# A change to a kernel

A Trainium2 kernel in raw Bass. Each change is traced through the code before it is run; then its result is given, and at the end why.

## The inputs

From the reference program:

~~~python
D_MODEL = 2048
BATCH = 1
SEQ = 256
DEPTH = 1
ROPE_THETA = 500000.0
NORM_EPS = 1e-6
BLOCK = 128
MAX_POS_OFFSET = 1024
MLA_HEADS = D_MODEL // 128
MLA_NOPE = 128
MLA_ROPE = 64
MLA_V = 128
MLA_QK = MLA_NOPE + MLA_ROPE
MLA_KV_RANK = D_MODEL // 4
MLA_WIDTH = MLA_HEADS * MLA_V
DIL_GROUPS = ((128, 1), (512, 4), (2048, 16))
DIL_N_GROUPS = 3
DIL_HEADS = D_MODEL // 256
DIL_HEAD_DIM = 128
DIL_ROT = DIL_HEAD_DIM // 4
DIL_WIDTH = DIL_HEADS * DIL_HEAD_DIM
DIL_QKV = 3 * DIL_N_GROUPS * DIL_WIDTH
IN_SIZES = (MLA_HEADS * MLA_QK, MLA_KV_RANK + MLA_ROPE, MLA_WIDTH, DIL_QKV, DIL_WIDTH, D_MODEL, D_MODEL)
IN_SPLITS = (3072, 3648, 5696, 14912, 15936, 17984)
IN_TOTAL = 20032
DEPTH_2 = 2
N_A_LAYERS = DEPTH_2 // 2
N_B_LAYERS = DEPTH_2 - N_A_LAYERS
HEAD_DIM = 128
N_HEADS = D_MODEL // HEAD_DIM
N_KV_A = 4
GROUP_A = N_HEADS // N_KV_A
IDX_HEADS = 16
IDX_DIM = 64
INDEX_TOPK = 256
PLE_DIM = 256
ROPE_THETA_2 = 10000.0
A_BLOCK = 64
B_BLOCK = 128
LN_EPS = 1e-5
def setup_inputs(seed=0):
    out = dict(first_inputs(seed))
    for name, value in second_inputs(seed + 1).items():
        if name != "x":
            out[name + "_2"] = value
    return out
def setup_inputs(seed=0):
    import zlib
    import numpy as np
    out = dict(_drawn_inputs(seed))
    spreads = {}
    factors = {'g_pre': 4.191, 'g_post': 5.315, 'g_kv': 8.0}
    for name, (base, spread) in spreads.items():
        noise = np.random.default_rng([zlib.crc32(name.encode()), seed]).standard_normal(out[name].shape)
        drawn = base * np.exp(spread * noise) if base else spread * noise
        out[name] = __import__('jax').numpy.asarray(drawn.astype(out[name].dtype))
    for name, factor in factors.items():
        out[name] = (out[name] * factor).astype(out[name].dtype)
    return out
~~~

## The kernel

This version passes the check below. Parts that the changes do not touch are left out, as marked.

~~~python
from contextlib import ExitStack
from collections import deque
import numpy as np
import concourse.bass as bass
from concourse import mybir
F32 = mybir.dt.float32
F32R = mybir.dt.float32r
I32 = mybir.dt.int32
ALU = mybir.AluOpType
ACT = mybir.ActivationFunctionType
AX = mybir.AxisListType.X
T = 256
D = 2048
KT = D // 128
NEG = -1e30
EPS = 1e-6
LN_EPS = 1e-5
ALPHA = 4 ** 0.25
INV_2PI = float(np.float32(1.0 / (2.0 * np.pi)))
MAGIC = 12582912.0
PI_A = 6.28125
PI_B = float(np.float32(np.round((2.0 * np.pi - PI_A) * 2.0 ** 22) / 2.0 ** 22))
PI_C = float(np.float32(2.0 * np.pi - PI_A - PI_B))
NRAW = 5
NADA = 4
NSPL = 3
AHEAD = NSPL - 1
R_MLA = (0, 32)
R_DIL = (32, 16)
R_A = (48, 64)
R_IDX = (112, 32)
NFREQ = 144
def inverse_frequencies():
    f = np.float32
    def first(r):
        e = np.arange(0, r, 2, dtype=f) / f(r)
        return (f(1.0) / np.power(f(500000.0), e)).astype(f)
    def second(half):
        e = -np.arange(half, dtype=f) / f(half)
        return np.power(f(10000.0), e).astype(f)
    return np.concatenate([first(64), first(32), second(64), second(32)])[None, :].astype(f)
def mask_table():
    q = np.arange(T)[:, None]
    k = np.arange(T)[None, :]
    rel = q - k
    causal = rel >= 0
    kinds = [causal, causal & (rel <= 128), causal & (rel % 4 == 0), causal & (rel % 16 == 0), rel > 0]
    m = np.stack([np.where(v, 0.0, NEG).astype(np.float32) for v in kinds], axis=0)
    return np.ascontiguousarray(np.concatenate([m[:, 0:128, 0:128], m[:, 128:, :]], axis=2).transpose(1, 0, 2))
Q0, KV0, ZM0, DQ0, ZD0, GM0, GD0 = 0, 3072, 3648, 5696, 14912, 15936, 17984
GATE0 = 10
STARTED = (2, 0, 3, 1, 4, 5, 6, 7, 8, 9, GATE0)
RESIDENT = (0, 1)
PARTIAL = (9, 2, 3, 4, 5, GATE0, 6, 7, 8)
OPENING = 4
OPEN_SLOTS = (*((n, 0) for n in STARTED), (0, 2), (1, 2), (2, 2), (3, 2),
              *((n, k) for k in (4, 6) for n in (2, 3, 0, 1)),
              *((n, k) for n in (4, 5, 6, 7, 8, 9, GATE0) for k in (2, 4, 6)),
              *((n, k) for n in STARTED for k in (8, 10)))
SEGMENTS = {n: ((0, 2), (2, 8), (8, 12)) for n in PARTIAL}
WHOLE = frozenset([*range(OPENING), 6, 9, 12, 15, 18, 21, 27])
SOURCES = {"w_in": ("w_in", 0), "w_ada": ("w_ada", 0), "w_kv_b": ("w_kv_b", 0), "w_mla": ("w_mla_proj", 0),
           "w_dil": ("w_dil_proj", 0), "w_o": ("w_o", 0), "w_a": ("w_in_a_2", 0), "w_oa": ("w_out_a_2", 0),
           "w_qb": ("w_q_b_2", 0), "w_kvb": ("w_kv_b_2", None), "w_ob": ("w_out_b_2", 0),
           "w_ple0": ("w_ple_2", 0), "w_ple1": ("w_ple_2", 1), "w_pg0": ("w_ple_gate_2", 0),
           "w_pg1": ("w_ple_gate_2", 1)}
def weight_plan():
    plan = []
    def plan_chunk(w, c0, n, nkt, k0=0):
        for k in range(k0, k0 + nkt, 2):
            plan.append(("w", w, c0, n, k))
    def plan_gemm(seq):
        for w, c0, n, nkt in seq:
            plan_chunk(w, c0, n, nkt)
    def dil_seq(u):
        seq = []
        for g in range(3):
            for part in range(3):
                seq.append(("w_in", DQ0 + 3072 * part + (g * 8 + 4 * u) * 128, 512, KT))
        seq.append(("w_in", ZD0 + 512 * u, 512, KT))
        return seq
    def mla_seq(m):
        return ([("w_in", ZM0 + 512 * m, 512, KT)] + [("w_in", Q0 + 384 * (2 * m + p), 384, KT) for p in range(2)]
                + [("w_kv_b", 512 * (2 * m + p), 512, 4) for p in range(2)])
    seq = dil_seq(0)
    opened = seq + mla_seq(0)[:1]
    def modulation(j):
        return [("ada", "w_ada", base + 128 * j, 1024, 0) for base in (2048, 0)]
    slots = [("w", "w_in", opened[n][1], 512, k) for n, k in OPEN_SLOTS]
    scale, shift = zip(*(modulation(j) for j in range(KT)))
    plan += [scale[0], shift[0], slots[0], slots[1], scale[1], slots[2], shift[1], slots[3]]
    later = [x for j in range(2, KT) for x in (scale[j], shift[j])]
    due = [*range(4, 16), *range(18, 34, 2), *range(35, 67, 4)]
    for n, slot in enumerate(slots[OPENING:], OPENING):
        plan.append(slot)
        plan += [x for x, at in zip(later, due) if at == n]
    for w, c0, cols, nkt in seq[:3]:
        plan_chunk(w, c0, cols, 4, 12)
    plan_gemm([("w_in", KV0, 288, KT), ("w_in", KV0 + 288, 288, KT)])
    for w, c0, cols, nkt in seq[3:]:
        plan_chunk(w, c0, cols, 4, 12)
    plan_chunk(*opened[GATE0][:3], 4, 12)
    plan_gemm(mla_seq(0)[1:] + mla_seq(1) + dil_seq(1) + mla_seq(2) + mla_seq(3))
    gate_slots = [("gate", "w_ada", 4096 + 512 * c, 512, k) for c in range(4) for k in range(0, KT, 2)]
    for w, c0, nkt in (("w_in", GM0, KT), ("w_in", GD0, KT), ("w_mla", 0, KT), ("w_dil", 0, 8), ("w_o", 0, KT)):
        for c in range(4):
            for k in range(0, nkt, 2):
                plan.append(("w", w, c0 + 512 * c, 512, k))
                if (gate_slots and (c0 == GD0 or (c0 == GM0 and (c == 3 or (c == 2 and k >= 8))) or w == "w_mla")
                        and k % 4 == 2):
                    plan.append(gate_slots.pop(0))
    fills = deque((f"w_ple{layer}", 512 * c, 512, 2) for layer in range(2) for c in range(4))
    plan_gemm([fills.popleft() for _ in range(2)])
    plan_gemm([("w_a", 5120, 384, KT), ("w_a", 5504, 384, KT), ("w_a", 5888, 336, KT), ("w_a", 2048, 512, KT),
               ("w_a", 2560, 512, KT)])
    for c in range(4):
        plan_gemm([("w_a", 3072 + 512 * c, 512, KT), ("w_a", 512 * c, 512, KT)])
    def ple_seq(layer):
        return [(f"w_pg{layer}", 512 * c, 512, KT) for c in range(4)]
    def out_seq(w):
        for k0, n in ((0, 12), (12, 4)):
            for c in range(2):
                plan_chunk(w, 512 * c, 512, n, k0)
        plan_gemm([(w, 512 * c, 512, KT) for c in (2, 3)])
    out_seq("w_oa")
    plan_gemm([fills.popleft() for _ in range(3)])
    plan_gemm(ple_seq(0))
    for c in range(4):
        plan_gemm([("w_qb", 2048 + 512 * c, 512, KT), ("w_qb", 512 * c, 512, KT),
                   ("w_kvb", 512 * c, 512, KT), ("w_kvb", 2048 + 512 * c, 512, KT)])
    out_seq("w_ob")
    plan_gemm(fills)
    plan_gemm(ple_seq(1))
    return plan
def packed_weights(inputs):
    parts = []
    for kind, w, c0, cols, k in weight_plan():
        name, layer = SOURCES[w]
        a = np.asarray(inputs[name])
        a = a if layer is None else a[layer]
        if kind == "ada":
            parts.append(a[:, c0:c0 + 128].T.reshape(-1))
            continue
        parts.append(a[k * 128:(k + 2) * 128, c0:c0 + cols].reshape(2, 128, cols).transpose(1, 0, 2).reshape(-1))
    return np.concatenate(parts)
A0, A1, A2, A3 = 4, 5, 6, 7
BEHIND = {
    69: "d0q0.0", 70: "d0q0.1", 71: "d0k0.0", 72: "d0k0.1", 89: "lat.0", 92: "lat.1 kpe.0 d0q1.0", 93: "lat.2",
    95: "kpe.1 d0q1.1", 96: "kpe.2 d0k1.0", 98: "d0k1.1 d0q2.0", 100: "d0q2.1 d0k2.0", 102: "d0k2.1", 103: "sd.0",
    104: "dil0.0", 105: "sm.0 dil0.1", 107: "dil0.2", 108: "dil0.3", 109: "dil0.4", 110: "dil0.5 dil0.6",
    111: "dil0.7", 112: "dil0.8", 114: "m0q0.0", 115: "dil0.9 m0q0.1", 116: "dil0.10", 117: "dil0.11 dil0.12",
    118: "dil0.13", 119: "dil0.14", 121: "m0q1.0", 122: "dil0.15 m0q1.1", 123: "m0k0.0 dil0.16",
    124: "dil0.17 dil0.18", 125: "m0k1.0 dil0.19", 126: "dil0.20", 127: "dil0.21", 128: "dil0.22", 129: "dil0.23",
    130: "mla0.0", 131: "mla0.1 mla0.2 mla0.3", 132: "mla0.4", 133: "mla0.5", 134: "mla0.6", 135: "mla0.7",
    141: "m1q0.0", 143: "m1q0.1", 149: "m1q1.0", 150: "m1q1.1", 151: "m1k0.0", 153: "m1k1.0", 154: "mla1.0",
    155: "mla1.1 mla1.2 mla1.3", 156: "mla1.4", 157: "mla1.5", 158: "mla1.6 mla1.7", 161: "d1q0.0", 162: "d1q0.1",
    169: "d1k0.0", 170: "d1k0.1", 185: "d1q1.0", 186: "d1q1.1", 193: "d1k1.0", 194: "d1k1.1", 209: "d1q2.0",
    210: "d1q2.1", 217: "d1k2.0", 218: "d1k2.1", 233: "dil1.0", 234: "dil1.1", 235: "dil1.2", 236: "dil1.3",
    237: "dil1.4", 238: "dil1.5 dil1.6", 239: "dil1.7 dil1.8", 240: "dil1.9", 241: "dil1.10", 242: "dil1.11 dil1.12",
    243: "dil1.13", 244: "dil1.14", 245: "dil1.15", 246: "dil1.16", 247: "dil1.17 dil1.18", 248: "dil1.19",
    249: "m2q0.0", 250: "dil1.20", 251: "dil1.21", 252: "dil1.22 m2q0.1", 253: "dil1.23", 257: "m2q1.0",
    258: "m2q1.1", 259: "m2k0.0", 261: "m2k1.0", 262: "mla2.0", 263: "mla2.1 mla2.2 mla2.3", 264: "mla2.4",
    265: "mla2.5", 266: "mla2.6 mla2.7", 277: "m3q0.0", 279: "m3q0.1", 285: "m3q1.0", 286: "m3q1.1", 287: "m3k0.0",
    289: "m3k1.0", 290: "mla3.0", 291: "mla3.1 mla3.2 mla3.3", 292: "mla3.4", 293: "mla3.5", 294: "mla3.6 mla3.7",
    383: "gs.0", 384: "gs.1", 385: "gg.0", 386: "gg.1 gs.2", 387: "gg.2 gs.3", 388: "gg.3", 390: "mx0.0", 391: "mx0.1", 394: "mx1.0 mx1.1",
    398: "mx2.0 mx2.1", 402: "mx3.0 mx3.1", 431: "rt.0", 434: "nx0.2 nx0.3 np0.3", 436: "nx0.4 nx0.5 nx0.6", 437: "nx0.7",
    442: "p3.0", 443: "qi0.0", 445: "qi0.1", 451: "qi1.0", 453: "qi1.1", 459: "qi2.0", 460: "qi2.1 key.0",
    461: "key.1", 462: "key.2", 463: "topk.0", 464: "topk.1", 465: "topk.2", 466: "topk.3", 467: "ka.0",
    470: "ka.1 topk.4", 471: "topk.5", 472: "topk.6", 473: "topk.7", 474: "topk.8 topk.9", 476: "topk.10 topk.11",
    477: "topk.12", 478: "topk.13 topk.14", 479: "topk.15", 480: "topk.16", 481: "topk.17", 482: "topk.18",
    483: "topk.19", 491: "aq0.0", 493: "aq0.1", 494: "att0.0", 495: "att0.1 att0.2", 496: "att0.3", 497: "att0.4",
    498: "att0.5", 499: "att0.6 att0.7", 507: "aq1.0", 509: "aq1.1", 510: "att1.0", 511: "att1.1 att1.2",
    512: "att1.3", 513: "att1.4", 514: "att1.5", 515: "att1.6 att1.7", 523: "aq2.0", 525: "aq2.1", 526: "att2.0",
    527: "att2.1 att2.2", 528: "att2.3", 529: "att2.4", 530: "att2.5", 531: "att2.6 att2.7", 539: "aq3.0",
    542: "aq3.1", 543: "att3.0", 544: "att3.1 att3.2", 545: "att3.3", 546: "att3.4", 547: "att3.5",
    548: "att3.6 att3.7", 572: "nx1.0 nx1.1 np1.2", 573: "nx1.2", 574: "nx1.3 np1.3", 575: "nx1.4",
    576: "nx1.5 nx1.6 nx1.7", 583: "xr0.0", 591: "xr1.0", 599: "xr2.0", 622: "bq0.0", 630: "bk0.0", 638: "st0.0",
    639: "st0.1 st0.2", 641: "st0.3", 642: "st0.4", 644: "st0.5", 645: "st0.6", 647: "st0.7", 648: "st0.8",
    649: "st0.9", 650: "st0.10 st0.11", 654: "bq1.0", 662: "bk1.0", 670: "st1.0", 671: "st1.1 st1.2", 672: "st1.3",
    673: "st1.4", 675: "st1.5", 676: "st1.6", 678: "st1.7", 679: "st1.8", 680: "st1.9", 681: "st1.10 st1.11",
    686: "bq2.0", 694: "bk2.0", 702: "st2.0", 703: "st2.1 st2.2", 704: "st2.3", 705: "st2.4", 707: "st2.5",
    708: "st2.6", 710: "st2.7", 711: "st2.8", 712: "st2.9", 713: "st2.10 st2.11", 718: "bq3.0", 726: "bk3.0",
    730: "st3.0", 731: "st3.1 st3.2", 733: "st3.3", 734: "st3.4", 736: "st3.5", 738: "st3.6", 739: "st3.7",
    741: "st3.8", 742: "st3.9", 743: "st3.10 st3.11", 767: "nx2.0 nx2.1 np2.2", 768: "nx2.2", 769: "nx2.3 np2.3",
    770: "nx2.4", 771: "nx2.5 nx2.6 nx2.7",
}
AFTER = {
    9: "open.1 rst.1", 13: "open.2", 17: "open.3", 20: "rst.2", 22: "late.0", 24: "rot.0", 30: "rst.3", 40: "open.4",
    42: "open.5", 50: "open.6", 53: "rot.1", 56: "rot.2", 58: "rot.3", 60: "rot.4", 64: "open.7",
    66: "p1.0", 304: "p2.0", 345: "r1.0", 346: "r1.1", 347: "r1.2", 348: "r1.3",
    352: "r1.4", 353: "r1.5", 354: "r1.6", 355: "r1.7", 384: "p2.1", 432: "rms.0 np0.0 np0.1",
    433: "nx0.0 nx0.1 np0.2", 531: "r2.0", 532: "r2.1", 534: "r2.2", 535: "r2.3", 536: "r2.4", 537: "r2.5",
    549: "r2.6", 550: "r2.7 lb.0", 570: "ln.0 np1.0 np1.1", 573: "pl.0", 581: "pl.1", 589: "pl.2", 597: "pl.3", 598: "r3.0",
    599: "r3.1", 600: "r3.2", 601: "r3.3", 605: "r3.4", 606: "r3.5", 608: "xr3.0 r3.6", 609: "r3.7", 726: "r4.0",
    727: "r4.1", 728: "r4.2", 729: "r4.3", 732: "r4.4", 735: "r4.5", 744: "r4.6 r4.7", 745: "lb.1", 765: "ln.1 np2.0 np2.1",
    768: "pl.4", 776: "pl.5", 784: "pl.6", 792: "pl.7",
}
def job_kinds():
    kind = {"dil0": "dil", "dil1": "dil", "lat": "lat", "kpe": "kpe", "sd": "silu", "sm": "silu", "gg": "gg", "gs": "gs",
            "key": "key", "topk": "topk", "ka": "qk", "xr3": "xr", "open": "open", "late": "late", "rot": "rot", "rst": "rst",
            "p1": "p1", "p2": "p2", "p3": "p3", "rms": "rms", "rt": "rt", "ln": "ln", "lb": "lb", "pl": "pl"}
    for n in range(4):
        kind.update({f"mla{n}": "att", f"att{n}": "att", f"st{n}": "st", f"mx{n}": "mx", f"xr{n}": "xr",
                     f"aq{n}": "qk", f"bq{n}": "copy", f"bk{n}": "copy", f"r{n + 1}": "row"})
        for p in range(2):
            kind.update({f"m{n}q{p}": "mq", f"m{n}k{p}": "mk"})
    for n in range(3):
        kind.update({f"nx{n}": "nx", f"np{n}": "np", f"qi{n}": "qi"})
        kind.update({f"d{u}{x}{n}": "qk" for u in range(2) for x in "qk"})
    return kind
KIND = job_kinds()
def side_fills(job, step):
    kind = KIND[job]
    if kind == "dil":
        return {0: (A0, A1, A3), 3: (A2, A1, A3), 4: (A0,), 5: (A2,)}.get(step % 6, ())
    if kind == "att":
        return {0: (A0, A1, A3), 4: (A2, A1, A3), 5: (A0, A1), 7: (A2, A3)}.get(step, ())
    if kind == "st":
        return {0: (A0, A1, A3), 8: (A2, A1, A3), 9: (A0, A1), 11: (A2, A3)}.get(step, ())
    if kind in ("qk", "mq"):
        return (A2, A3) if step == 1 else ()
    if kind == "qi":
        return ((A2,) if job == "qi2" else (A2, A3)) if step == 1 else ()
    if kind in ("copy", "xr"):
        return (A2, A3)
    if kind == "mk":
        return (A2,)
    if kind == "lat":
        return (A2, A3) if step == 2 else ()
    if kind in ("kpe", "key"):
        return (A2,) if step == 2 else ()
    if kind == "gg":
        return (A3,)
    if kind == "mx":
        return (A0 + (2 * int(job[2]) + step) % 4,)
    if kind == "nx":
        return (A0 + step % 4,)
    if kind == "topk":
        return (A0 + step % 2,) if step < 4 or 8 <= step < 16 else ()
    return ()
def signals(job, step):
    kind = KIND[job]
    if kind in ("qk", "mq", "qi") and step == 0:
        return {"roped": 2}
    if kind in ("kpe", "key"):
        return ({"roped": 2}, {"doubled": 1}, {})[step]
    if kind == "dil":
        return {1: {"negmaxed": 1}, 2: {"exped": 1}, 5: {"side_hi": 1}}.get(step % 6, {})
    if kind == "att":
        return {1: {"negmaxed": 2}, 2: {"exped": 1}, 3: {"exped": 1}}.get(step, {})
    if kind == "st":
        return {3: {"log_made": 3}, 6: {"decayed": 1}, 7: {"exped": 1}}.get(step, {})
    if kind == "silu":
        return {"silued": 1}
    if kind == "mk":
        return {"mv_copied": 1}
    if kind == "lat":
        return {2: {"side_hi": 2}}.get(step, {})
    if kind == "row":
        return {"x_hi": 1, "x_lo": 1}
    if kind in ("mx", "nx"):
        return {"x_hi": 1}
    if kind == "open":
        return {"x_hi": 1, "x_lo": 1}
    if kind == "np":
        return {"rows_made": 1} if step == 0 or job == "np0" else {"rows_made": 1, "rows_gp": 1}
    if kind == "topk":
        return {"ranked": 1} if step < 4 or 8 <= step < 16 else {"penned": 1} if step in (7, 19) else {}
    return {}
def product_runs():
    runs, slots = {}, []
    def run(name, cols=512, operand="X", k0=0, k1=KT):
        runs[name] = (cols, operand, k0, k1)
    def part(name, k0, k1):
        slots.extend((name, k) for k in range(k0, k1, 2))
    def whole_run(name, cols=512, operand="X", k1=KT):
        run(name, cols, operand, 0, k1)
        part(name, 0, k1)
    first = [f"d0{x}{g}" for g in range(3) for x in "qkv"] + ["d0z", "m0z"]
    for n, k in OPEN_SLOTS:
        if n in RESIDENT:
            part(first[n], k, k + 2)
            continue
        g = next(g for g, (lo, hi) in enumerate(SEGMENTS[n]) if lo <= k < hi)
        run(f"p{g}_{n}", 512, "X", *SEGMENTS[n][g])
        part(f"p{g}_{n}", k, k + 2)
    for n, name in enumerate(first):
        run(name, 512, "X", 0 if n in RESIDENT else 12, KT)
    for name in first[:3]:
        part(name, 12, KT)
    whole_run("kv0", 288)
    whole_run("kv1", 288)
    for name in first[3:]:
        part(name, 12, KT)
    def quad(m):
        if m:
            whole_run(f"m{m}z")
        for p in range(2):
            whole_run(f"m{m}q{p}", 384)
        for p in range(2):
            whole_run(f"m{m}k{p}", 512, "C", 4)
    quad(0)
    quad(1)
    for g in range(3):
        for x in "qkv":
            whole_run(f"d1{x}{g}")
    whole_run("d1z")
    quad(2)
    quad(3)
    for name in ("gm", "gd", "om"):
        for c in range(4):
            whole_run(f"{name}{c}")
    for c in range(4):
        whole_run(f"od{c}", 512, "B", 8)
    for c in range(4):
        whole_run(f"oo{c}")
    for c in range(2):
        whole_run(f"pe0{c}", 512, "P", 2)
    for c in range(3):
        whole_run(f"qi{c}", (384, 384, 336)[c])
    whole_run("ka")
    whole_run("va")
    for c in range(4):
        whole_run(f"ag{c}")
        whole_run(f"aq{c}")
    def out_runs(name):
        for k0, k1 in ((0, 12), (12, KT)):
            for c in range(2):
                run(f"{name}{c}")
                part(f"{name}{c}", k0, k1)
        for c in (2, 3):
            whole_run(f"{name}{c}")
    out_runs("oa")
# ... lines 334 to 346 left out
NAT_RUNS = frozenset([f"d{u}{x}{g}" for u in range(2) for x in "qk" for g in range(3)] + ["kv0", "ka"]
# ... lines 348 to 355 left out
        assert len(self.blocks) == len(self.slots)
        for n, (name, k) in zip(self.blocks, self.slots):
            assert self.plan[n][3] == self.runs[name][0] and self.plan[n][4] == k
        self.slot_of = {n: s for s, n in enumerate(self.blocks)}
        self.at = {x: s for s, x in enumerate(self.slots)}
        self.whole = WHOLE | {s for s, (name, k) in enumerate(self.slots) if self.runs[name][1] == "P"}
        self.rank = [sum(x not in self.whole for x in range(s)) for s in range(len(self.slots))]
        self.user = {self.rank[s]: s for s in range(len(self.slots)) if s not in self.whole}
        self.ordinal = {}
        for kind in ("ada", "gate"):
            for x, n in enumerate(n for n in range(len(self.plan)) if self.plan[n][0] == kind):
                self.ordinal[n] = x + 1
        self.raw_homes()
        self.bank_pairs()
        self.items()
        self.counts()
    def raw_homes(self):
        held, taken = {}, {"w": 0, "ada": 0}
        self.home, self.before, self.nth = [], [], []
        for n, block in enumerate(self.plan):
            if n in self.blocks[:OPENING]:
                b = NRAW + NADA + self.blocks.index(n)
            elif block[0] == "ada":
                b = NRAW + taken["ada"] % NADA
                taken["ada"] += 1
            else:
                b = taken["w"] % NRAW
                taken["w"] += 1
            prev, count = held.get(b, (None, 0))
            self.home.append(b)
            self.before.append(prev)
            self.nth.append(count + 1)
            held[b] = (n, count + 1)
    def bank_pairs(self):
        self.pair, turn, sums = {}, 0, 0
        for name, k in self.slots:
            if name in self.pair:
                continue
            if name[0] == "p" and name[2:3] == "_":
                self.pair[name] = ((A0, A1), (A2, A3))[sums % 2]
                sums += 1
            elif name in ("d0q0", "d0k0"):
                self.pair[name] = ((0, 1), (2, 3))[name == "d0k0"]
            else:
                self.pair[name] = ((0, 1), (2, 3))[turn % 2]
                turn += 1
    def items(self):
        self.walk = []
        def side(text):
            for x in text.split():
                job, step = x.split(".")
                self.walk.append(("piece", job, int(step)))
        def takes(n, s):
            while n < len(self.plan) and self.slot_of.get(n, s) <= s:
                if self.slot_of.get(n) not in self.whole:
                    self.walk.append(("take", n, 0))
                n += 1
            return n
        n = takes(self.blocks[OPENING - 1] + 1, OPENING + AHEAD)
        for s, (name, k) in enumerate(self.slots):
            if s >= OPENING:
                n = takes(n, s + AHEAD)
            self.walk.append(("slot", s, 0))
            side(BEHIND.get(s + 1, ""))
            if k + 2 == self.runs[name][3] and s >= OPENING:
                self.walk.append(("move", name, 0))
            if s == OPENING - 1:
                self.walk += [("move", f"p0_{x}", 0) for x in STARTED[:OPENING] if x not in RESIDENT]
            side(AFTER.get(s + 1, ""))
    def counts(self):
        nth = {b: 1 for b in (3, A0, A1, A2, A3)}
        count = {"side": 4, "half": 0}
        self.fill, self.after, self.use, self.half = {}, {}, {}, {}
        self.nat, self.nat_before, self.seen_nat = {}, {}, []
        for kind, a, b in self.walk:
            if kind == "slot":
                name = self.slots[a][0]
                if name not in self.use:
                    self.use[name] = []
                    for bank in self.pair[name]:
                        nth[bank] = nth.get(bank, 0) + 1
                        self.use[name].append((bank, nth[bank]))
                if self.slots[a][1] + 2 == self.runs[name][3]:
                    count["half"] += 1
                    self.half[name] = count["half"]
                    if name in NAT_RUNS:
                        self.nat[name] = (len(self.seen_nat) + 1) % 2
                        self.nat_before[name] = self.seen_nat[-2] if len(self.seen_nat) > 1 else None
                        self.seen_nat.append(name)
            elif kind == "piece":
                self.fill[(a, b)] = []
                for bank in side_fills(a, b):
                    nth[bank] += 1
                    count["side"] += 1
                    self.fill[(a, b)].append((bank, nth[bank], count["side"]))
                for name, times in signals(a, b).items():
                    count[name] = count.get(name, 1 * (name in ("x_hi", "x_lo"))) + times
                    self.after[(a, b, name)] = count[name]
def first_and_second_block(nc, i, out):
    o = Order()
    plan, slots, runs = o.plan, o.slots, o.runs
    fill, after, at, use = o.fill, o.after, o.at, o.use
    ctx = ExitStack()
    place = [0]
    for _, _, _, cols, _ in plan:
        place.append(place[-1] + 256 * cols)
    def sem(name):
        return ctx.enter_context(nc.semaphore(name))
    def sb(name, where, shape, dt=F32):
        return nc.alloc_sbuf_tensor_at(name, shape, dt, offset=where)
    P = [ctx.enter_context(nc.psum_tensor(f"G{n}", [128, 512], F32)) for n in range(4)]
    P += [ctx.enter_context(nc.psum_tensor(f"A{n}", [128, 512], F32)) for n in range(4)]
    raw = [sb(f"raw{n}", 8320 + 4096 * n, [128, 1024]) for n in range(NRAW)]
    whi = [sb(f"whi{n}", 28800 + 4096 * n, [128, 1024], F32R) for n in range(NSPL)]
    wlo = [sb(f"wlo{n}", 41088 + 4096 * n, [128, 1024], F32R) for n in range(NSPL)]
    XH = sb("XH", 53376, [128, KT, T], F32R)
    XL = sb("XL", 69760, [128, KT, T], F32R)
    FT = sb("FT", 86144, [128, KT, T])
    ident = sb("ident", 102528, [128, 128])
    ones = sb("ones", 103040, [128, 128])
    masks = sb("masks", 103552, [128, 4, 384])
    cosT = sb("cosT", 109696, [128, 2, NFREQ])
    sinT = sb("sinT", 110848, [128, 2, NFREQ])
    small = sb("small", 112000, [128, 64])
    nat = [sb(f"nat{n}", 112256 + 4096 * n, [128, 2, 512]) for n in range(2)]
    dil = sb("dil", 120448, [128, 9216])
    kept = sb("kept", 157312, [128, len(PARTIAL), 2, 512])
    raw += [sb(f"ada{n}", 194176 + 8192 * n, [128, 2048]) for n in range(NADA)]
    posi = sb("posi", 226944, [128, 4], I32)
    posf = sb("posf", 226976, [128, 4])
    part = [kept[:, n] for n in range(len(PARTIAL))]
    raw += [part[PARTIAL.index(n)].rearrange("p h n -> p (h n)") for n in STARTED[-OPENING:]]
    sqx = dil[:, 0:4096].rearrange("p (k t) -> p k t", k=KT)
    cs = dil[:, 4096:6144]
    rst = dil[:, 6656:6912]
    ang = dil[:, 6912:7200].rearrange("p (h f) -> p h f", h=2)
    turns = dil[:, 7200:7488].rearrange("p (h f) -> p h f", h=2)
    inv = dil[:, 7488:7632]
    cols_ = dil[:, 7632:7680]
    mods = dil[:, 7712:7744]
    crow = kept[0:1, 2:4].rearrange("p a h n -> p (a h n)")
    csil = small[:, 0:16]
    BH = sb("BH", 157312, [128, 8, T], F32R)
    BL = sb("BL", 165504, [128, 8, T], F32R)
    dqT = dil[:, 0:3072].rearrange("p (g h t) -> p g h t", g=3, h=4)
    dkT = dil[:, 3072:6144].rearrange("p (g h t) -> p g h t", g=3, h=4)
    dV = dil[:, 6144:9216].rearrange("p (g q n) -> p g q n", g=3, q=2)
    mqT = sb("mqT", 173696, [128, 6, T])
    mkT = sb("mkT", 179840, [128, 4, T])
    mV = sb("mV", 183936, [128, 2, 512])
    mG = [sb(f"mG{n}", 188032 + 4096 * n, [128, 2, 512]) for n in range(2)]
    dG = mG[1]
    ra = [sb(f"ra{n}", 196224 + 512 * n, [128, 128]) for n in range(2)]
    rb = [sb(f"rb{n}", 197248 + 512 * n, [128, 128]) for n in range(2)]
    S1 = sb("S_", 198272, [128, 1536])
    PT1 = sb("PT_", 204416, [128, 1536])
    st1 = sb("st_", 210560, [128, 32])
    CH = sb("CH", 210688, [128, 4, T], F32R)
    CL = sb("CL", 214784, [128, 4, T], F32R)
    kz = sb("kz", 218880, [128, 2, T])
    kr2 = sb("kr2", 220928, [128, T])[:, :]
    gk = PT1[:, 0:512]
    kpe = S1[:, 1024:1536].rearrange("p (h n) -> p h n", h=2)
    GL = [dil[:, 4096 * n:4096 * n + 4096].rearrange("p (q n) -> p q n", q=2) for n in range(2)]
    Xn = sb("Xn", 173696, [128, 2, D])
    GG = sb("GG", 190080, [128, D])
    pT = sb("pT", 198272, [128, 4, T])
    accg = sb("accg", 202368, [128, D])
    gbb = sb("gbb", 210560, [128, D])
    gh = [sb(f"gh{n}", 153216 + 2048 * n, [128, 512], F32R) for n in range(2)]
    gl = [sb(f"gl{n}", 220800 + 2048 * n, [128, 512], F32R) for n in range(2)]
    ones_r = sb("ones_r", 224896, [128, 128], F32R)
    sq = sb("sq", 218752, [128, 512])
    rc = [sb(f"rc{n}", 202368 + 2048 * n, [128, 512]) for n in range(2)]
    rd = [sb(f"rd{n}", 206464 + 2048 * n, [128, 512]) for n in range(2)]
    CP = sb("CP", 210560, [128, 3072])
    st2 = sb("st2", 222848, [128, 96])
    pen = sb("pen", 223232, [128, 384])
    kTa = dil[:, 0:1024].rearrange("p (h t) -> p h t", h=4)
    Va = dil[:, 1024:2048].rearrange("p (q n) -> p q n", q=2)
    qTa = dil[:, 2048:3072].rearrange("p (h t) -> p h t", h=4)
    Gd = [dil[:, 3072 + 1024 * n:4096 + 1024 * n].rearrange("p (q n) -> p q n", q=2) for n in range(2)]
    S2 = dil[:, 5120:6656]
    E2 = dil[:, 6656:8192]
    C2 = CP[:, 0:1536]
    PT2 = CP[:, 1536:3072]
    LB = CP[:, 0:D]
    PL = CP[:, D:3072].rearrange("p (q n) -> p q n", q=2)
    LG = GG
    score_sum = C2[:, 0:512].rearrange("p (q t) -> p q t", q=2)
    ki2 = C2[:, 512:768]
    qiT = FT[:, 8:16, :]
    wi = st2[:, 32:64].rearrange("p (h n) -> p h n", h=2)
    m8 = st2[:, 64:80].rearrange("p (h n) -> p h n", h=2)
    strict = masks[:, 1, :]
    ln_stats = small[:, 0:48].rearrange("p (h c s) -> p h c s", h=2, c=4)
    ln_mean = small[:, 48:52].rearrange("p (h s) -> p h s", h=2)
    raw_landed = [sem(f"raw_landed{n}") for n in range(NRAW + NADA + OPENING)]
    c_landed, cols_landed, inv_landed, pos_landed = sem("c_landed"), sem("cols_landed"), sem("inv_landed"), sem("pos_landed")
    x_landed = [sem(f"x_landed{n}") for n in range(4)]
    csil_landed, ident_landed, mask_landed = sem("csil_landed"), sem("ident_landed"), sem("mask_landed")
    gk_landed, gp_landed, gb_landed, x2_landed, pT_landed = (sem(f"{n}_landed") for n in ("gk", "gp", "gb", "x2", "pT"))
    strict_landed, lg_landed, lb_landed, pl_landed = (sem(f"{n}_landed") for n in ("strict", "lg", "lb", "pl"))
    spilled = {(layer, c): sem(f"spilled{layer}{c}") for layer in range(2) for c in range(4)}
    out_landed = [sem(f"out_landed{n}") for n in range(4)]
    slot_done, half_done, side_full, squares_summed = (sem(n) for n in ("slot_done", "half_done", "side_full", "squares_summed"))
    moved = [sem(f"moved_G{n}") for n in range(4)] + [sem(f"moved_A{n}") for n in range(4)]
    hi_done, lo_done, modulated, gated = (sem(n) for n in ("hi_done", "lo_done", "modulated", "gated"))
    x_hi, x_lo, side_hi, rows_made, rows_gp = (sem(n) for n in ("x_hi", "x_lo", "side_hi", "rows_made", "rows_gp"))
    squared, sq_added, rst_root, normed, h_ready = (
        sem(n) for n in ("squared", "sq_added", "rst_root", "normed", "h_ready"))
    csil_done, ang_done, ang_abs, ang_cos, tables = (sem(n) for n in ("csil_done", "ang_done", "ang_abs", "ang_cos", "tables"))
    ones_set, kz_set = sem("ones_set"), sem("kz_set")
    gate_hi, gate_lo = sem("gate_hi"), sem("gate_lo")
    roped, doubled, negmaxed, exped, silued, mv_copied = (
        sem(n) for n in ("roped", "doubled", "negmaxed", "exped", "silued", "mv_copied"))
    lat_squared, lat_sum, lat_root, lat_normed = (sem(n) for n in ("lat_squared", "lat_sum", "lat_root", "lat_normed"))
    row_squared, rms_sum, rms_root, ln_var, ln_root, ln_ready, row_scaled, gained = (
        sem(n) for n in ("row_squared", "rms_sum", "rms_root", "ln_var", "ln_root", "ln_ready", "row_scaled", "gained"))
    log_made, positive_made, decayed, ranked, penned = (sem(n) for n in ("log_made", "positive_made", "decayed", "ranked", "penned"))
    ple_added, vector_step, scalar_step = sem("ple_added"), sem("vector_step"), sem("scalar_step")
    def operand(name):
        return {"X": (XH, XL), "C": (CH, CL), "B": (BH, BL), "P": (None, None)}[runs[name][1]]
    def whole_operand(name):
        return pT[:, 2 * int(name[2]):2 * int(name[2]) + 2, :] if name[:2] == "pe" else FT
    def heads4(b, hf):
        return b[:, hf, :].rearrange("p (h d) -> p h d", h=4)
    def score_place(qb, h, by_half):
        if qb == 0:
            return A0, h * 128, h * 128
        if by_half:
            return (A1, A3)[h % 2], (h // 2) * 256, 512 + (h % 2) * 512 + (h // 2) * 256
        return (A1, A3)[h // 2], (h % 2) * 256, 512 + h * 256
    def head_tiles(S, by_half):
        at = [score_place(qb, h, by_half)[2] + 128 * kb for qb in range(2) for h in range(4) for kb in range(qb + 1)]
        return [S[:, x:x + 128] for x in at]
    def transposed(job):
        if job[0] == "d":
            return (dqT, dkT)[job[2] == "k"][:, int(job[3])].rearrange("p h t -> p (h t)")
        if job[0] == "m":
            p = int(job[3])
            return (mqT[:, 3 * p:3 * p + 3, :] if job[2] == "q" else mkT[:, 2 * p:2 * p + 2, :]).rearrange("p h t -> p (h t)")
        if job[0:2] == "qi":
            c = int(job[2])
            return qiT[:, 3 * c:3 * c + (3, 3, 2)[c], :].rearrange("p h t -> p (h t)")
        return (qTa if job[1] == "q" else kTa)[:, :, :].rearrange("p h t -> p (h t)")
    def rope_parts(job):
        kind = KIND[job]
        if job == "kpe":
            return [(kpe[:, hf, 0:64].rearrange("p (h d) -> p h d", h=1), 0,
                     kpe[:, hf, 128:192].rearrange("p (h d) -> p h d", h=1), 1, R_MLA) for hf in range(2)]
        b = nat[o.nat["qi2" if job == "key" else job]]
        if job == "key":
            return [(b[:, hf, 272:336].rearrange("p (h d) -> p h d", h=1), 0,
                     b[:, hf, 384:448].rearrange("p (h d) -> p h d", h=1), 1, R_IDX) for hf in range(2)]
        if kind == "mq":
            return [(b[:, hf, 0:384].rearrange("p (h d) -> p h d", h=2), 128,
                     b[:, hf, 384:512].rearrange("p (h d) -> p h d", h=2), 2, R_MLA) for hf in range(2)]
        if kind == "qi":
            nh = (6, 6, 4)[int(job[2])]
            v = [b[:, hf, 0:64 * nh].rearrange("p (h d) -> p h d", h=nh) for hf in range(2)]
            return [(v[hf], 0, v[hf], nh, R_IDX) for hf in range(2)]
        freqs = R_DIL if job[0] == "d" else R_A
        return [(heads4(b, hf), 0, heads4(b, hf)[:, :, 0:2 * freqs[1]], 4, freqs) for hf in range(2)]
    def rope_views(job, hf):
        src, off, dst, heads, (f0, r) = rope_parts(job)[hf]
        late = KIND[job] == "qi" or job == "key" or job[0] in "ka"
        late = late and job != "kpe"
        width = 2 * r * heads
        x = src[:, :, off:off + 2 * r].rearrange("p h (s r) -> p h s r", s=2)
        ta = (rc if late else ra)[hf][:, 0:width].rearrange("p (h s r) -> p h s r", h=heads, s=2)
        tb = (rd if late else rb)[hf][:, 0:width].rearrange("p (h s r) -> p h s r", h=heads, s=2)
        c = cosT[:, hf, f0:f0 + r][:, None, None, :].to_broadcast([128, heads, 2, r])
        s = sinT[:, hf, f0:f0 + r][:, None, :].to_broadcast([128, heads, r])
        return x, ta, tb, c, s, dst.rearrange("p h (s r) -> p h s r", s=2)
    def shift_no(k):
        return next(o.ordinal[n] for n in range(len(plan)) if plan[n][0] == "ada"
                    and plan[n][2] == 128 * (k if k < 2 else k | 1))
    def row_source(job):
        return {"kpe": "kv1", "key": "qi2", "lat": "kv1"}.get(job, job)
    def index_heads(step):
        g, n = (8 * (step // 2), 8) if step < 4 else (4 * ((step - 8) // 2), 4)
        return range(g + step % 2, g + n, 2)
    def moved_count(name, hf):
        return use[name][hf]
    def tile_reader(job, j):
        return at[({"r1": "gd3", "r2": "aq3", "r3": "pg03", "r4": "bv3"}[job], 2 * j)]
    def last_slot(name):
        return at[(name, runs[name][3] - 2)]
    def ple_rows(job):
        return last_slot({"mx": "om3", "nx0": "oo3", "nx1": "oa3", "nx2": "ob3"}["mx" if job[:2] == "mx" else job])
    def mask_of(kind, qb, nk):
        return masks[:, kind, 128 * qb:128 * qb + nk]
    def att_kind(job):
        n = int(job[3])
        if job[0] == "m":
            return n, S1, PT1, st1, 192 ** -0.5
        return n, S2, PT2, st2, 128 ** -0.5
    def gate_of(job, h, qb):
        return (mG if job[0] == "m" else Gd)[int(job[-1]) % 2][:, qb, h * 128:(h + 1) * 128]
    def tensor_program():
        pe = nc.tensor
        def first_rows():
            pe.wait_ge(c_landed, 16)
            pe.wait_ge(ones_set, 1)
            for n in range(4):
                pe.matmul(P[A0 + n][:, :], ones[0:1, :], crow[:, 512 * n:512 * n + 512],
                          start=True, stop=True).then_inc(side_full, 1)
        def open_products():
# ... lines 665 to 702 left out
        def first_phase_ready(s, name, k):
            if s in o.whole:
                pe.wait_ge(h_ready, k + 2)
            else:
                pe.wait_ge(x_lo, k // 2 + 1)
# ... lines 708 to 741 left out
        def transposes(f, srcs):
            bank, nth, _ = f
            pe.wait_ge(moved[bank], nth - 1)
            for n, a in enumerate(srcs):
                ins = pe.transpose(P[bank][0:a.shape[1], 128 * n:128 * n + 128], a, ident[:, :])
            ins.then_inc(side_full, 1)
# ... lines 748 to 813 left out
        def weights_turned(job, step, S, count):
            pe.wait_ge(exped, after[(job, count, "exped")])
            tiles = head_tiles(S, job[0] == "m") if KIND[job] != "dil" else [S[:, n * 128:(n + 1) * 128] for n in range(9)]
            for n, f in enumerate(fill[(job, step)]):
                transposes(f, tiles[4 * n:4 * n + 4])
# ... lines 819 to 831 left out
        def heads_turned(job, step, S, pv):
            rows = S[:, 0:1024].rearrange("p (q n) -> p q n", q=2)
            for bank, nth, _ in fill[(job, pv)]:
                pe.wait_ge(moved[bank], nth)
            for p, f in enumerate(fill[(job, step)]):
                transposes(f, [rows[:, qb, h * 128:(h + 1) * 128] for h in (2 * p, 2 * p + 1) for qb in range(2)])
# ... lines 838 to 855 left out
        def stick(job, step):
            if step == 0:
                scores(job, lambda h, q, nk: [(qTa[:, h, q], kTa[:, h, 0:nk])])
            elif step == 8:
                weights_turned(job, step, S2, 7)
            elif step == 9:
                for bank, nth in use[f"bv{job[2]}"]:
                    pe.wait_ge(moved[bank], nth)
                weighted_values(job, step, PT2, lambda h, kb: Va[:, kb, h * 128:(h + 1) * 128])
            elif step == 11:
                heads_turned(job, step, S2, 9)
# ... lines 867 to 901 left out
        def new_rows(job, step):
            if job[:2] == "mx":
                src, k = GL[0], 4 * int(job[2]) + 2 * step
                pe.wait_ge(rows_made, int(job[2]) + 1)
            else:
                src, k = Xn, 2 * step
                part_job, c = f"np{job[2]}", step // 2
                pe.wait_ge(rows_made, after[(part_job, c, "rows_made")] + 4)
                if c and part_job != "np0":
                    pe.wait_ge(rows_gp, after[(part_job, c, "rows_gp")])
            transposes(fill[(job, step)][0], [src[:, hf, (k + j) * 128:(k + j + 1) * 128] for j in range(2) for hf in range(2)])
# ... lines 913 to 988 left out
    def scalar_program():
        ac = nc.scalar
        step_no = [0]
        def own(ins):
            ins.then_inc(scalar_step, 1)
            step_no[0] += 1
            return step_no[0]
        def squares(n):
            ac.wait_ge(x_landed[n], 16)
            s4 = slice(4 * n, 4 * n + 4)
            ac.activation(sqx[:, s4, :], FT[:, s4, :], ACT.Square).then_inc(squared, 1)
        def silu_of_c(n):
            ac.wait_ge(side_full, n + 1)
            ac.activation(cs[:, 512 * n:512 * n + 512], P[A0 + n][:, :], ACT.Silu).then_inc(moved[A0 + n], 1)
        def tile_rows(k):
            ac.wait_ge(normed, k + 1 if k < 2 else 3 + k // 4)
            ac.wait_ge(modulated, shift_no(k))
            ac.activation(FT[:, k, :], FT[:, k, :], ACT.Identity, bias=mods[:, k:k + 1],
                          scale=small[:, 40 + k:41 + k]).then_inc(h_ready, 1)
        def pair_rows(j):
            ac.wait_ge(h_ready, 2 * j + 2)
            ac.activation(XH[:, 2 * j:2 * j + 2, :], FT[:, 2 * j:2 * j + 2, :], ACT.Copy).then_inc(x_hi, 1)
        def take(n):
            if plan[n][0] != "w":
                return
            r, cols = o.rank[o.slot_of[n]], plan[n][3]
            ac.wait_ge(raw_landed[o.home[n]], 16 * o.nth[n])
            if r >= NSPL:
                ac.wait_ge(slot_done, o.user[r - NSPL] + 1)
            ac.activation(whi[r % NSPL][:, 0:2 * cols], raw[o.home[n]][:, 0:2 * cols], ACT.Copy).then_inc(hi_done, 1)
        def product_done(name, hf):
            if hf == 0:
                ac.wait_ge(half_done, o.half[name])
            else:
                ac.wait_ge(slot_done, last_slot(name) + 1)
# ... lines 1024 to 1063 left out
        def move_rows(name, dst, func=ACT.Copy):
            cols = runs[name][0]
            for hf in range(2):
                product_done(name, hf)
                bank = use[name][hf][0]
                ac.activation(dst[:, hf, 0:cols], P[bank][:, 0:cols], func).then_inc(moved[bank], 1)
        def move(name):
# ... lines 1071 to 1086 left out
            elif name in ("d1z", "m1z", "m2z", "m3z"):
                gate_room(name)
                move_rows(name, dG if name[0] == "d" else mG[int(name[1]) % 2], ACT.Silu)
            elif name[:2] in ("gm", "gd"):
                c = int(name[2])
# ... lines 1092 to 1115 left out
        def move_part(name):
            g, n = int(name[1]), int(name[3:])
            if g:
                return
            for hf in range(2):
                product_done(name, hf)
                bank = use[name][hf][0]
                dst = part[PARTIAL.index(n)][:, hf, :]
                if hf == 0 and n in STARTED[-OPENING:]:
                    ac.wait_ge(slot_done, OPENING)
                ac.activation(dst, P[bank][:, :], ACT.Copy).then_inc(moved[bank], 1)
        def turned_rows(job, step, dst):
            bank, nth, no = fill[(job, step)][0]
            n = min(512, dst.shape[1])
            ac.wait_ge(side_full, no)
            ac.activation(dst[:, 0:n], P[bank][:, 0:n], ACT.Copy).then_inc(moved[bank], 1)
        def weights_moved(job, step, PT):
            for n in (0, 2):
                bank, nth, no = fill[(job, step)][n]
                w = min(512, PT.shape[1] - 512 * n) if KIND[job] != "dil" or n == 0 else 128
                ac.wait_ge(side_full, no)
                ac.activation(PT[:, 512 * n:512 * n + w], P[bank][:, 0:w], ACT.Copy).then_inc(moved[bank], 1)
        def heads_moved(job, step, tile0):
            bank, nth, no = fill[(job, step)][0]
            ac.wait_ge(side_full, no)
            ac.activation(FT[:, tile0:tile0 + 2, :], P[bank][:, :].rearrange("p (h n) -> p h n", h=2),
                          ACT.Copy).then_inc(moved[bank], 1)
# ... lines 1143 to 1192 left out
        def new_tiles(job, step):
            k = 4 * int(job[2]) + 2 * step if job[:2] == "mx" else 2 * step
            bank, nth, no = fill[(job, step)][0]
            ac.wait_ge(side_full, no)
            if step == 0:
                ac.wait_ge(slot_done, ple_rows(job) + 1)
            ac.activation(XH[:, k:k + 2, :], P[bank][:, :].rearrange("p (k n) -> p k n", k=2),
                          ACT.Copy).then_inc(x_hi, 1)
        def head_tiles_split(job, j):
            ac.wait_ge(slot_done, tile_reader(job, j) + 1)
            if job == "r3":
                f = fill[(f"xr{j // 2}", 0)][j % 2]
            else:
                f = fill[({"r1": "mla", "r2": "att", "r4": "st"}[job] + str(j // 2), 11 if job == "r4" else 7)][j % 2]
            ac.wait_ge(moved[f[0]], f[1])
            ac.activation(XH[:, 2 * j:2 * j + 2, :], FT[:, 2 * j:2 * j + 2, :], ACT.Copy).then_inc(x_hi, 1)
        def latent(step):
# ... lines 1210 to 1217 left out
            elif step == 2:
                for n, (bank, nth, no) in enumerate(fill[("lat", 2)]):
                    ac.wait_ge(side_full, no)
                    ac.activation(CH[:, 2 * n:2 * n + 2, :], P[bank][:, :].rearrange("p (k n) -> p k n", k=2),
                                  ACT.Copy).then_inc(side_hi, 1)
        def rotary(step):
# ... lines 1224 to 1237 left out
        def piece(job, step):
# ... lines 1239 to 1269 left out
            elif kind == "silu":
                dst, name = (dG, "d0z") if job == "sd" else (mG[0], "m0z")
                for hf in range(2):
                    ac.wait_ge(moved[use[name][hf][0]], use[name][hf][1])
# ... lines 1274 to 1333 left out
    def vector_program():
        ve = nc.vector
        step_no = [0]
        def own(ins):
            ins.then_inc(vector_step, 1)
            step_no[0] += 1
            return step_no[0]
# ... lines 1341 to 1382 left out
        def scale_of(k, n, no):
            ve.wait_ge(modulated, no)
            ve.scalar_tensor_tensor(out=small[:, 40 + k:40 + k + n], in0=mods[:, 16 + k:16 + k + n], scalar=1.0,
                                    in1=cols_[:, 32 + k:32 + k + n], op0=ALU.add, op1=ALU.mult)
        def norm_rows(k, n):
            ve.tensor_tensor(FT[:, k:k + n, :], FT[:, k:k + n, :],
                             rst[:, None, :].to_broadcast([128, n, T]), ALU.mult).then_inc(normed, 1)
        def pair_rows(j):
            ve.wait_ge(x_hi, j + 1)
            ve.tensor_tensor(XL[:, 2 * j:2 * j + 2, :], FT[:, 2 * j:2 * j + 2, :],
                             XH[:, 2 * j:2 * j + 2, :].bitcast(F32), ALU.subtract).then_inc(x_lo, 1)
        def product_done(name, hf):
            if hf == 0:
                ve.wait_ge(half_done, o.half[name])
            else:
                ve.wait_ge(slot_done, last_slot(name) + 1)
        def nat_room(name):
            prev = o.nat_before[name]
            if prev == "kv0":
                ve.wait_ge(side_full, fill[("lat", 2)][1][2])
            elif prev is not None:
                ve.wait_ge(side_full, fill[(prev, 1)][1][2])
# ... lines 1405 to 1415 left out
        def move_with_part(name, dst, n):
            for hf in range(2):
                bank, nth = use[f"p2_{n}"][hf]
                ve.wait_ge(moved[bank], nth)
                product_done(name, hf)
                bank = use[name][hf][0]
                ve.tensor_tensor(dst[:, hf, :], P[bank][:, :], part[PARTIAL.index(n)][:, hf, :],
                                 ALU.add).then_inc(moved[bank], 1)
        def move(name):
# ... lines 1425 to 1429 left out
            elif name == "m0z":
                ve.wait_ge(moved[use["d0z"][1][0]], use["d0z"][1][1])
                move_with_part(name, mG[0], GATE0)
            elif name[:2] == "d0" and name not in ("d0q0", "d0k0"):
                g, x = int(name[3]), "qkv".index(name[2])
# ... lines 1435 to 1512 left out
        def turned_rows(job, step, dst):
            bank, nth, no = fill[(job, step)][1]
            w = dst.shape[1] - 512
            ve.wait_ge(side_full, no)
            ve.tensor_copy(dst[:, 512:512 + w], P[bank][:, 0:w]).then_inc(moved[bank], 1)
        def weights_moved(job, step, PT):
            bank, nth, no = fill[(job, step)][1]
            ve.wait_ge(side_full, no)
            ve.tensor_copy(PT[:, 512:1024], P[bank][:, :]).then_inc(moved[bank], 1)
        def heads_moved(job, step, tile0):
            bank, nth, no = fill[(job, step)][1]
            ve.wait_ge(side_full, no)
            ve.tensor_copy(FT[:, tile0 + 2:tile0 + 4, :],
                           P[bank][:, :].rearrange("p (h n) -> p h n", h=2)).then_inc(moved[bank], 1)
# ... lines 1527 to 1685 left out
        def new_tiles(job, step):
            k = 4 * int(job[2]) + 2 * step if job[:2] == "mx" else 2 * step
            bank, nth, no = fill[(job, step)][0]
            ve.wait_ge(x_hi, after[(job, step, "x_hi")])
            ve.tensor_tensor(XL[:, k:k + 2, :], P[bank][:, :].rearrange("p (k n) -> p k n", k=2),
                             XH[:, k:k + 2, :].bitcast(F32), ALU.subtract).then_inc(moved[bank], 1)
        def latent(step):
# ... lines 1693 to 1705 left out
            else:
                for n, (bank, nth, no) in enumerate(fill[("lat", 2)]):
                    ve.wait_ge(side_hi, n + 1)
                    ve.tensor_tensor(CL[:, 2 * n:2 * n + 2, :], P[bank][:, :].rearrange("p (k n) -> p k n", k=2),
                                     CH[:, 2 * n:2 * n + 2, :].bitcast(F32), ALU.subtract).then_inc(moved[bank], 1)
        def doubled_rows(job, step):
            b = kpe if job == "kpe" else nat[o.nat["qi2"]]
# ... lines 1713 to 1758 left out
        def gate_rows(c):
            s = slice(512 * c, 512 * c + 512)
            bank, nth, no = fill[("gg", c)][0]
            ve.wait_ge(side_full, no)
            if c == 0:
                ve.wait_ge(gb_landed, 16)
                ve.wait_ge(gp_landed, 16)
            ve.tensor_tensor(gbb[:, s], P[bank][:, :], gbb[:, s], ALU.add).then_inc(moved[bank], 1)
            ve.wait_ge(moved[bank], nth)
            gg_step.append(own(ve.tensor_tensor(GG[:, s], GG[:, s], gbb[:, s], ALU.mult)))
        def post_norm():
            ve.wait_ge(row_squared, 8)
            for hf in range(2):
                t = own(ve.tensor_reduce(small[:, 8 + hf:9 + hf], small[:, 4 * hf:4 * hf + 4], AX, ALU.add))
            ve.wait_ge(vector_step, t)
            ve.tensor_scalar(small[:, 20:22], small[:, 8:10], 1.0 / D, EPS, ALU.mult, ALU.add).then_inc(rms_sum, 1)
            ve.wait_ge(rms_root, 1)
            t = own(ve.reciprocal(small[:, 18:20], small[:, 20:22]))
            ve.wait_ge(vector_step, t)
            ve.wait_ge(x2_landed, 16)
        def centred(c, hf):
            s = slice(512 * c, 512 * c + 512)
            d = Xn[:, hf, s]
            return own(ve.scalar_tensor_tensor(out=d, in0=d, scalar=ln_mean[:, hf, 0:1], in1=LG[:, s],
                                               op0=ALU.subtract, op1=ALU.mult))
# ... lines 1784 to 1887 left out
    def gpsimd_program():
        gp = nc.gpsimd
        def move(name):
            if name[:2] != "pe":
                return
            layer, c = int(name[2]), int(name[3])
            for bank, nth in use[name]:
                gp.wait_ge(moved[bank], nth)
            gp.dma_start(i["spill"][layer, c], nat[o.nat[name]][:, :, :]).then_inc(spilled[(layer, c)], 16)
        def piece(job, step):
# ... lines 1898 to 1931 left out
            elif kind == "lb":
                for f in fill[("st3", 11) if step else ("att3", 7)]:
                    gp.wait_ge(moved[f[0]], f[1])
                gp.dma_start(LB, i["ln_b_2"][step:step + 1, :].to_broadcast([128, D])).then_inc(lb_landed, 16)
# ... lines 1936 to 1978 left out
        def store(c):
            sp.wait_ge(ple_added, 8 + 2 * c + 2)
            sp.dma_start(out[0].rearrange("(h p) n -> p h n", p=128)[:, :, 512 * c:512 * c + 512],
                         Xn[:, :, 512 * c:512 * c + 512]).then_inc(out_landed[c], 16)
# ... lines 1983 to 1997 left out
_INS = ["x", "c", "positions", "b_ada", "g_post", "g_kv", "positions_2", "ln_g_2", "ln_b_2"]
def kernel(**inputs):
# ... lines 2000 to 2014 left out
    for name, a in given.items():
        arrays[f"in_{name}"] = a
        aps[name] = nc.dram_tensor(f"in_{name}", a.shape, mybir.dt.from_np(a.dtype), kind="ExternalInput").ap()
    aps["spill"] = nc.dram_tensor("spill", (2, 4, 128, 2, 512), F32, kind="Internal").ap()
    out = nc.dram_tensor("out_0", (1, T, D), F32, kind="ExternalOutput").ap()
# ... lines 2020 to 2023 left out
~~~

## The check

Each version is built for the chip and then run in the instruction-level simulator with its race detector on. The run must end, and the outputs must be finite and agree with the reference within bounds. A version can fail by a data race, a semaphore race, a deadlock, NaN or inf, wrong values, a read of memory that it has not written, or a refusal by the build. The simulator fills memory that was never written with NaN and refuses most reads of bytes that still belong to an earlier tile. The race detector takes semaphore waits and drains, with what follows from them, as order. Queue order serves between TensorE's matmuls and transposes, except in the row-tile case below; on another engine it does not order a compute instruction's write after an earlier compute instruction's read, whatever the distance. It also counts as data races, when nothing orders them, two engines on one PSUM bank and 32-partition quadrant, reads included; two matmuls from different row tiles of one tiling mode into one bank and quadrant; and two Pool instructions in which different Q7 cores both read or both write the same 16 partitions, the cores being counted from each operand's start partition. A wait on an engine's compute instruction covers its earlier compute instructions. Most reads of SBUF or PSUM bytes last written under another tensor's name are refused, padding included.

## Change 1, to the kernel above

~~~diff
--- before.py
+++ after.py
@@ -503,15 +503,15 @@
     mqT = sb("mqT", 173696, [128, 6, T])
     mkT = sb("mkT", 179840, [128, 4, T])
     mV = sb("mV", 183936, [128, 2, 512])
-    mG = [sb(f"mG{n}", 188032 + 4096 * n, [128, 2, 512]) for n in range(2)]
+    mG = [sb(f"mG{n}", 210688 + 4096 * n, [128, 2, 512]) for n in range(2)]
     dG = mG[1]
     ra = [sb(f"ra{n}", 196224 + 512 * n, [128, 128]) for n in range(2)]
     rb = [sb(f"rb{n}", 197248 + 512 * n, [128, 128]) for n in range(2)]
     S1 = sb("S_", 198272, [128, 1536])
     PT1 = sb("PT_", 204416, [128, 1536])
     st1 = sb("st_", 210560, [128, 32])
-    CH = sb("CH", 210688, [128, 4, T], F32R)
-    CL = sb("CL", 214784, [128, 4, T], F32R)
+    CH = sb("CH", 188032, [128, 4, T], F32R)
+    CL = sb("CL", 192128, [128, 4, T], F32R)
     kz = sb("kz", 218880, [128, 2, T])
     kr2 = sb("kr2", 220928, [128, T])[:, :]
     gk = PT1[:, 0:512]
~~~

### Trace

1. The hunk alters three lines of placement and nothing else.
- `mG`: `mG[0]` goes from 188032 to 210688 and `mG[1]` (`dG`) from 192128 to 214784, each `[128, 2, 512]`, 4096 bytes per partition.
- `CH`: 210688 to 188032, `[128, 4, 256]` F32R, 4096 bytes.
- `CL`: 214784 to 192128, likewise.
- No semaphore, PSUM bank, shape or index changes. Total space is unchanged, because equal sizes swap places.

2. Alignment and range. All four offsets are multiples of 4, and the element rule of the Trainium skill's SBUF page is met. New extents are CH 188032–192128, CL 192128–196224, mG[0] 210688–214784 and mG[1] 214784–218880. Neighbours `mV` (ends 188032), `ra` (starts 196224), `st_` (ends 210688) and `kz` (starts 218880) are only touched at their edges. No operand becomes illegal.

3. Which other names alias the new CH and CL? `kept` is `sb("kept", 157312, [128, len(PARTIAL), 2, 512])`, with nine entries of 4096 bytes: 157312 to 194176. Entry 7 is 185984–190080, with half 1 at 188032–190080. Entry 8 is 190080–194176. `ada0` begins at 194176. So CH tiles 0–1 lie on half 1 of entry 7, CH tiles 2–3 on half 0 of entry 8, CL tiles 0–1 on half 1 of entry 8, and CL tiles 2–3 on the first 2048 bytes of `ada0`.

4. Who owns entries 7 and 8? `PARTIAL = (9, 2, 3, 4, 5, GATE0, 6, 7, 8)`, so index 7 holds run 7 and index 8 holds run 8. `first` is d0q0, d0k0, d0v0, d0q1, d0k1, d0v1, d0q2, d0k2, d0v2, d0z, m0z. Run 7 is d0k2 and run 8 is d0v2. Their sums over k 0 to 12 are kept until `move_with_part` reads `part[PARTIAL.index(n)][:, hf, :]`.

5. When are those sums read? OPEN_SLOTS counts 11 + 4 + 8 + 21 + 22 = 66. The first three runs' tails take slots 67–72, kv0 73–80 and kv1 81–88. Then come d0q1 89–90, d0k1 91–92, d0v1 93–94, d0q2 95–96, d0k2 97–98, d0v2 99–100, d0z 101–102 and m0z 103–104. The d0k2 move follows slot 98 and the d0v2 move follows slot 100.

6. When are CH and CL written? `BEHIND` gives `93: "lat.2"`. Scalar then executes `ac.activation(CH[:, 2 * n:2 * n + 2, :], ...).then_inc(side_hi, 1)` for n = 0 and 1. Vector waits `ve.wait_ge(side_hi, n + 1)` and writes CL. In walk order this lies five slots before the d0k2 move and seven before d0v2's. Before the change, these bytes received mG only at the d0z and m0z moves, after both reads.

7. Could the overwrite and the reads be unordered, making it a race first? On Vector, the lat.2 subtracts wait on both CH increments, and the walk places the d0k2 move later, so CH write precedes the kept read with a semaphore between. The CL write and the d0v2 read are on one engine, write before read, with Vector's own wait on `vector_step` in the d0k1 rope (behind slot 96) between them. Entry 7's own last write is the p2_7 part, in the opening slots up to 66. Vector's lat steps begin at slot 89, and the lat.2 transposes need the normalised rows. The exact waits in `latent` and `move_part` are left out, so this last ordering rests on the visible `lat_normed` name rather than a printed line.

8. What does the d0k2 move read? Half 0 is bytes 185984–188032, untouched and valid. Half 1 is 188032–190080, last written as `CH` tiles 0–1, but read under the name `kept`. The check refuses most reads of bytes last written under another tensor's name. The dispatch lines from 1435 are partly left out, but the kept sums of k 0 to 12 have no other printed consumer for run 7.

9. Remaining place: the new mG. It overlies `ada2` and the head of `ada3`, whose blocks are consumed in the opening; CH used those bytes at slot 93, earlier than mG's slot 102. Later `gbb` (210560–218752) arrives by DMA, and mG is read until `mla3.6` at 294. The wait guarding that load is in `sync_program` or `gpsimd_program`, left out, so this stays open and lies far later.

10. CL tiles 2–3 on `ada0`: modulation is finished by the opening, and `ra` inside the same `ada0` is written from slot 69 on. No earlier fault is shown here.

11. Weighing: the overwrite of live partial sums in entries 7 and 8 is met on every schedule in walk order. First met is the d0k2 move's half 1, a refused read of CH's bytes; wrong values would be the result only if the read were let through, and a race is possible only through unseen waits. The forecast is a refused read of another tensor's data.

Verdict before the run: it reads memory that it has not written, or goes out of bounds (chance of passing: 3 in 100).

### Result

The version read memory that it had not written, or went out of bounds.

~~~text
RuntimeError: Attempt to read data for sbuf tensor kept_72 (id: 29) accessed memory that's potentially conflicting with
  - CH_93 (line 465, 
~~~

## Trying a fix

Step 8 found it: `kept_72` is the refused read, `CH_93` (line 465) the conflicting writer; the message is cut after that. `CH` and `CL` need `kept` entries 7 and 8 spent before `lat.2`, so reordering `PARTIAL` preserves the swap while entries 2 and 3 stay clear for `crow`.

~~~diff
--- before.py
+++ after.py
@@ -52,5 +52,5 @@
 STARTED = (2, 0, 3, 1, 4, 5, 6, 7, 8, 9, GATE0)
 RESIDENT = (0, 1)
-PARTIAL = (9, 2, 3, 4, 5, GATE0, 6, 7, 8)
+PARTIAL = (9, 7, 5, 4, 8, GATE0, 6, 2, 3)
 OPENING = 4
 OPEN_SLOTS = (*((n, 0) for n in STARTED), (0, 2), (1, 2), (2, 2), (3, 2),
~~~

Entries 7 and 8 now hold runs 2 and 3, read after slots 72 and 90, before `lat.2` at 93. Runs 7 and 8 use entries 1 and 4, whose next tenants come after slot 104, and their opening blocks miss `crow`. The entry count is unchanged. Two risks rest on left-out lines: that `lat_normed` follows the run 3 read, and that the `gbb` load waits for the last `mG` read. Both are likely sound. Chance of passing: 77 in 100.

The patched version passed the check.

The run confirms that reordering `PARTIAL` cures the fault and keeps the whole swap; the patch adds no wait. Line 465 is the allocation line inside `sb`, not a write: the message names the tensor `CH` that conflicts, and that the bytes were written as `CH` follows from the walk. The two orderings guessed from left-out lines, `lat_normed` after the run 3 read and the `gbb` load after the last `mG` read, met no race in this run, though neither line is shown. The patched version was not run on a chip.

## Why change 1 failed

The check's rule decides it: most reads of bytes last written under another tensor's name are refused, and this one was. Before the change these bytes went to `mG`, whose first writes are the d0z and m0z moves, placed after the reads of runs 7 and 8.

A chip would be harmed too (not run). Vector waits on `side_hi` for each `CH` write before the `CL` subtract of the same tiles, and the walk places both subtracts ahead of the d0k2 move, so latent values would be added in place of the sums for k 0 to 12.

The trace in hindsight. The forecast was right. Steps 3 to 6 decided it, and step 8 named the read and the refusal. The counts (66 opening slots, d0k2 at 97–98, d0v2 at 99–100) recompute.

Step 6 is false in "received mG only at the d0z and m0z moves": d1z, m1z, m2z and m3z also write `mG` through `move_rows`, all later, so the argument stands. Step 3's list of aliases is incomplete: `Xn` (173696–190080) and `GG` (190080–198272) also overlie the new `CH` and `CL`, though the message does not turn on them.

Step 7's ordering of the last `kept` write before lat.2 rested on left-out lines, as did step 8's dispatch. The message shows a read of `kept` refused because of `CH`; it names neither the move nor the entry, which the walk supplies. Step 9's `gbb` doubt and step 10's `ada0` overlap remain in the patched version, which keeps all three moved placements; it passed, so the check found no fault at either.

To carry over. When two equal-sized buffers swap addresses, list every other name laid over each range and check that the last read of the earlier tenant is ordered before the first write of the later one, at both ends of the new occupant's life, since the two buffers may start and stop living at different times.
